# A change to a kernel

A Trainium2 kernel in raw Bass. Each change is traced through the code before it is run; then its result is given, and at the end why.

## The inputs

From the reference program:

~~~python
D_MODEL = 1024
BATCH = 1
SEQ = 512
DEPTH = 2
MIX_WIDTH = D_MODEL
A_WIDTH = MIX_WIDTH // 2
B_WIDTH = MIX_WIDTH - A_WIDTH
A_HEADS = 4
A_V_HEAD = A_WIDTH // A_HEADS
A_QK_HEAD = A_V_HEAD // 2
B_HEAD = 64
B_Q_HEADS = B_WIDTH // B_HEAD
B_KV_HEADS = 2
B_REP = B_Q_HEADS // B_KV_HEADS
GRID_W = 64
ROPE_THETA = 10000.0
NUM_BUCKETS = 32
MAX_DISTANCE = 128
Q_BLOCK = 128
EPS = 1e-6
SPLIT_SIZES = [A_WIDTH, A_WIDTH, A_WIDTH, A_WIDTH,
               B_WIDTH, B_KV_HEADS * B_HEAD, B_KV_HEADS * B_HEAD, B_WIDTH]
IN_COLS = sum(SPLIT_SIZES)
SPLIT_POINTS = [int(v) for v in np.cumsum(SPLIT_SIZES)[:-1]]
N_META = 16
BLOCK = 128
A_HEADS_2 = 8
A_HEAD_DIM = 64
IDX_HEADS = 8
IDX_DIM = 64
TOPK_MAX = 256
N_BUCKETS = 32
B_HEADS = 4
B_QK_DIM = 128
B_V_DIM = 256
ROPE_BASE = 10000.0
C_HEADS = 16
C_HEAD_DIM = 64
D_FF = 2816
CONV_WIDTH = 3
A_Q = A_HEADS_2 * A_HEAD_DIM
A_IQ = IDX_HEADS * IDX_DIM
B_QK = B_HEADS * B_QK_DIM
B_V = B_HEADS * B_V_DIM
EVEN_OUT = A_Q + B_V
def setup_inputs(seed=0):
    out = dict(first_inputs(seed))
    for name, value in second_inputs(seed + 1).items():
        if name != "x":
            out[name + "_2"] = value
    return out
def setup_inputs(seed=0):
    import zlib
    import numpy as np
    out = dict(_drawn_inputs(seed))
    spreads = {}
    factors = {'q_norm_g': 7.156,
     'k_norm_g': 6.982,
     'even_gn_gain_2': 3.692,
     'ffn_conv_b_2': 8.0,
     'rel_bias_2': 3.351}
    for name, (base, spread) in spreads.items():
        noise = np.random.default_rng([zlib.crc32(name.encode()), seed]).standard_normal(out[name].shape)
        drawn = base * np.exp(spread * noise) if base else spread * noise
        out[name] = __import__('jax').numpy.asarray(drawn.astype(out[name].dtype))
    for name, factor in factors.items():
        out[name] = (out[name] * factor).astype(out[name].dtype)
    return out
~~~

## The kernel

This version passes the check below. Parts that the changes do not touch are left out, as marked.

~~~python
import math
from contextlib import ExitStack
import numpy as np
import concourse.bass as bass
from concourse import mybir
F32 = mybir.dt.float32
F32R = mybir.dt.float32r
ACT = mybir.ActivationFunctionType
ALU = mybir.AluOpType
AX = mybir.AxisListType
P = 128
D = 1024
KD = D // P
SEQ = 512
# ... lines 15 to 22 left out
A_HEADS, A_DV, A_DQK = 4, 128, 64
# ... lines 24 to 40 left out
NEVER = -1e30
OUT_OF_RANKING = -3.0e38
# ... lines 43 to 49 left out
        self.sem, self.base = sem, COUNT_START
    def at(self, n):
        return self.base + n
def tables():
# ... lines 54 to 61 left out
    half = BUCKETS // 2
# ... lines 63 to 80 left out
    before = (n[:, None] < n[None, :]).astype(f)
    from_key_on = (n[:, None] >= n[None, :]).astype(f)
    flip = eye[::-1].copy()
    square = np.stack([eye, may_see, (may_see - 1) * f(-OUT_OF_RANKING), (may_see - 1) * f(-8 * NEVER), before,
# ... lines 85 to 89 left out
def open_core(nc, ctx, dram):
# ... lines 91 to 96 left out
    def sb(name, shape, dt=F32, side=None, into=ctx):
        tile = into.enter_context(nc.sbuf_tensor(own(name), shape, dt, side=side))
        if -(-4 * math.prod(shape[1:]) // ROW_UNIT) % 2:
            into.enter_context(nc.sbuf_tensor(own("row_pad"), [P, ROW_UNIT // 4], F32, side=side))
        return tile
    def ps(name, shape, into=ctx):
        return into.enter_context(nc.psum_tensor(own(name), shape, F32))
    def count(name):
        counter = Count(ctx.enter_context(nc.semaphore(name)))
        c.counters.append(counter)
        return counter
    c.sb, c.ps, c.count = sb, ps, count
    ctx.enter_context(nc.sbuf_tensor("right_pad", [P, ROW_UNIT // 4], F32, side="right"))
    c.hT = sb("hT", [P, KD, TOK])
    c.square = sb("square", [P, 7, P])
    c.eye, c.may_see, c.rank_mask, c.logit_mask, c.before, c.from_key_on, c.flip = (
        c.square[:, i, :] for i in range(7))
# ... lines 114 to 118 left out
    c.hi = [sb(f"panel_hi{j}", [P, PANEL], F32R) for j in range(2)]
    c.lo = [sb(f"panel_lo{j}", [P, PANEL], F32R) for j in range(2)]
    c.landed = [count(f"panel_landed{j}") for j in range(2)]
    c.hi_made, c.lo_made = count("panel_hi_made"), count("panel_lo_made")
    c.product_ready = count("product_ready")
# ... lines 124 to 131 left out
    c.squared = count("squared")
# ... lines 133 to 156 left out
    c.sum_added = count("sum_added")
    c.sums_ready = count("sums_ready")
    c.root_made = count("root_made")
    c.rstd_ready = count("rstd_ready")
# ... lines 161 to 181 left out
    c.rope_root = count("rope_root")
    c.rope_normed = count("rope_normed")
    c.rope_part = count("rope_part")
    c.rope_made = count("rope_made")
# ... lines 186 to 191 stand in the diff
    c.qk_hi = count("qk_hi")
    c.qk_lo = count("qk_lo")
    c.v_taken = count("v_taken")
# ... lines 195 to 224 left out
        count(name) for name in ("index_keys", "index_added", "rank_step", "bias_next", "bias_rest"))
# ... lines 226 to 229 left out
        count(name) for name in ("tables_landed", "lines_stored", "lines_repeated", "bias_landed"))
# ... lines 231 to 236 left out
    c.panels = Panels(c)
    return c
class Panels:
# ... lines 240 to 242 left out
        first = len(self.list)
# ... lines 244 to 251 left out
    def load(self, sp, g):
# ... lines 253 to 257 left out
        for out, src in seg.load(panel_view(self.c.raw[g % 2], product), i):
            sp.dma_start(out, src).then_inc(self.c.landed[g % 2].sem, 16)
    def hi(self, act, g):
        if g >= len(self.list):
            return
        c, product = self.c, self.list[g][0]
        used = product.chunks * product.cols
        act.wait_ge(c.landed[g % 2].sem, COUNT_START + self.landings[g])
        if g >= 2:
            act.wait_ge(c.product_ready.sem, COUNT_START + self.list[g - 2][3])
        act.activation(c.hi[g % 2][:, 0:used], c.raw[g % 2][:, 0:used], ACT.Copy).then_inc(c.hi_made.sem, 1)
    def lo(self, dve, g):
        if g >= len(self.list):
            return
        c, product = self.c, self.list[g][0]
        used = product.chunks * product.cols
        dve.wait_ge(c.hi_made.sem, COUNT_START + g + 1)
        dve.tensor_tensor(c.lo[g % 2][:, 0:used], c.raw[g % 2][:, 0:used], c.hi[g % 2][:, 0:used].bitcast(F32),
                          ALU.subtract).then_inc(c.lo_made.sem, 1)
    def hi_and_lo(self, dve, g):
# ... lines 278 to 280 left out
        dve.wait_ge(c.product_ready.sem, COUNT_START + self.list[g - 2][3])
# ... lines 282 to 287 left out
    def tiles_before(self, g):
        return self.list[g - 1][3] if g else 0
# ... lines 290 to 312 left out
        self.panels, self.load, self.tiles, self.take = panels, load, tiles, take
# ... lines 314 to 316 left out
        self.first = None
# ... lines 318 to 331 left out
def row_tile(pe, out, at, u, v, w_hi, w_lo, act_hi, act_lo, chunks, before_chunk=None, between=None):
# ... lines 333 to 348 left out
def product_stage(c, product, acts, split, ring, ahead, solo=False):
    nc, panels = c.nc, c.panels
    act_hi, act_lo = acts
    first = product.first
    n_panels = sum(s.panels for s in product.segments)
    n_tiles = sum(s.panels * len(s.tiles) for s in product.segments)
    tile_0 = panels.tiles_before(first)
    with ExitStack() as stage:
# ... lines 357 to 360 left out
        def take_tiles(who, eng, took, g):
            _, seg, i, _ = panels.list[g]
            at = panels.tiles_before(g) - tile_0
            for j in range(len(seg.tiles)):
                if who == "dve":
                    ahead.dve(eng, at + j - 1)
                if (who == "dve") if solo else ((at + j) % 2 == (0 if who == "act" else 1)):
                    eng.wait_ge(c.product_ready.sem, COUNT_START + tile_0 + at + j + 1)
                    seg.take(who, eng, i, j, psum[(at + j) % ring]).then_inc(took.sem, 1)
        with nc.Block() as block:
# ... lines 371 to 391 left out
            def _(pe):
                for g in range(first, first + n_panels):
                    _, seg, i, _ = panels.list[g]
                    w_hi, w_lo = panels.split(pe, g)
                    for j, tile in enumerate(seg.tiles):
# ... lines 397 to 407 left out
                        done.then_inc(c.product_ready.sem, 1)
    c.act_took.base += 0 if solo else (n_tiles + 1) // 2
    c.dve_took.base += n_tiles if solo else n_tiles // 2
class Side:
    BANKS = 0
    POOL_LOWS = ()
# ... lines 414 to 434 left out
def led_product_stage(c, product, src, tokens, gain, split, update=None, side=None, opened=False, total=None, summed=False, held=None,
                      spread=None):
    nc, panels = c.nc, c.panels
    first = product.first
    n_panels = sum(s.panels for s in product.segments)
    tile_0 = panels.tiles_before(first)
    kinds = [tile[0] for seg in product.segments for _ in range(seg.panels) for tile in seg.tiles]
    wide = "T" in kinds
    own = side.BANKS if side is not None else 0
    width = 2 if wide and tokens > SEQ else 1
# ... lines 445 to 455 left out
    doubled = padded and not wide
# ... lines 457 to 460 left out
    with ExitStack() as stage:
        tail = c.sb("tail_rows", [P, 256], into=stage) if doubled else None
        def acts_to(at):
            return sum(by_act(n) for n in range(at + 1))
        def last_tail(at):
# ... lines 466 to 472 stand in the diff
        psum = [banks[:, width * r:width * (r + 1), :] for r in range(ring if update is None else COLUMNS)]
        if update is not None:
# ... lines 475 to 480 stand in the diff
        def take_tiles(who, eng, took, g):
            _, seg, i, _ = panels.list[g]
            at = panels.tiles_before(g) - tile_0
            for j in range(len(seg.tiles)):
# ... lines 485 to 487 left out
                if is_tail(at + j) and who == "dve":
                    eng.wait_ge(c.tail_moved.sem, c.tail_moved.at(n))
                    eng.tensor_tensor(tail[0:rest], tail[0:rest], out[0:rest, 0, 0:256], ALU.add).then_inc(c.tail_added.sem, 1)
                if by_act(at + j) == (who == "act"):
                    eng.wait_ge(c.product_ready.sem, COUNT_START + tile_0 + at + j + 1)
# ... lines 493 to 501 left out
        with nc.Block() as block:
# ... lines 503 to 508 left out
                    if side is not None:
                        side.load_behind(sp, g - first)
            @block.scalar
# ... lines 512 to 525 stand in the diff
                    for k in range(KD):
                        norm.act_square(act, k)
# ... lines 528 to 538 stand in the diff
                        side.act(act, g - first)
            @block.vector
            def _(dve):
                chain = Chain(dve, c.dve_step)
                if not opened:
                    panels.lo(dve, first)
                for k in range(KD):
                    if update is not None:
                        update.dve_scale(dve, k)
                        if k:
                            parts.dve_lo(dve, k - 1)
                        update.dve_add(dve, k)
                    else:
                        parts.dve_lo(dve, k)
                if update is not None:
                    parts.dve_lo(dve, KD - 1)
                else:
                    panels.lo(dve, first + 1)
                if doubled:
                    dve.wait_ge(c.pool_step.sem, c.pool_step.at(1))
# ... lines 559 to 567 stand in the diff
                        side.dve(dve, g - first, chain)
            @block.gpsimd
            def _(pool):
                if padded:
# ... lines 572 to 579 stand in the diff
            @block.tensor
            def _(pe):
                if own:
                    stream(c, pe, free, 4)
                if padded:
                    pe.wait_ge(c.pool_step.sem, c.pool_step.at(2 if doubled else 3))
                def tile_at(at):
                    g = next(g for g in range(first, first + n_panels) if at < panels.tiles_before(g + 1) - tile_0)
                    _, seg, _, _ = panels.list[g]
                    return seg.tiles[at - panels.tiles_before(g) + tile_0], g
                def chunk(at, k):
                    tile, g = tile_at(at)
                    w_hi, w_lo = (panel_view(t[g % 2], product) for t in (c.hi, c.lo))
                    for x, (w, a) in enumerate(((w_hi, parts.hi), (w_hi, parts.lo), (w_lo, parts.hi))):
                        begin, end = k == 0 and x == 0, k == KD - 1 and x == 2
                        if tile[0] == "T":
                            done = pe.matmul(psum[at][:, 0, 0:tokens], tile[1](w, k), a[:, k, 0:tokens], start=begin, stop=end)
                        else:
                            _, t, u, v = tile
                            done = pe.matmul(psum[at][:, 0, 0:v - u], a[:, k, t * P:(t + 1) * P], w[:, k, u:v], start=begin, stop=end)
                    return done
                def open_by_chunk():
# ... lines 602 to 618 stand in the diff
                    pe.wait_ge(c.tail_doubled.sem, c.tail_doubled.at(1))
                    tail_tile(pe, psum[at], tile[1] * P, tile[2], tile[3], w_hi, w_lo, parts.hi,
                              product.chunks).then_inc(c.product_ready.sem, 1)
                if opening:
                    open_by_chunk()
                for g in range(first, first + n_panels):
                    _, seg, i, _ = panels.list[g]
                    w_hi, w_lo = panels.split(pe, g)
                    for j, tile in enumerate(seg.tiles):
                        at = panels.tiles_before(g) - tile_0 + j
                        if opening and at <= opening[-1]:
# ... lines 630 to 633 left out
                        if at == (ring if own else SUMS if wide else COLUMNS) and not own:
                            pe.wait_ge(c.root_made.sem, c.root_made.at(norm.roots))
                        before = None
                        if at == 0:
                            before = lambda k: parts.wait(pe, k)
                        between = side.between(pe, at) if side is not None else None
                        if wide and not opening and at == (1 if summed else 2 if own else 3):
# ... lines 641 to 648 left out
                        done.then_inc(c.product_ready.sem, 1)
# ... lines 650 to 662 left out
class Update:
    def __init__(self, c, x, mix):
        self.c, self.x, self.mix = c, x, mix
        self.room = ExitStack()
        self.spread = c.ps("update_spread", [P, SEQ], self.room)
    def dve_scale(self, dve, k):
        dve.tensor_tensor(self.mix[:, k, :], self.mix[:, k, :], self.spread[:], ALU.mult).then_inc(self.c.mix_spread.sem, 1)
    def dve_add(self, dve, k):
        c = self.c
        dve.wait_ge(c.mix_spread.sem, c.mix_spread.at(k + 1))
        dve.tensor_tensor(self.x[:, k, :], self.x[:, k, :], self.mix[:, k, :], ALU.add).then_inc(c.x_added.sem, 1)
    def wait(self, eng, k):
        eng.wait_ge(self.c.x_added.sem, self.c.x_added.at(k + 1))
# ... lines 676 to 679 left out
def out_normed_stage(c, product, acts, split, gain, update):
    nc, panels = c.nc, c.panels
    act_hi, act_lo = acts
    mix = update.mix
    first, RING = product.first, 3
    n_panels = sum(s.panels for s in product.segments)
    tile_0 = panels.tiles_before(first)
    with ExitStack() as stage:
        psum = [c.ps(f"product{r}", [P, 2, 512], stage) for r in range(RING)]
        sums = c.ps("mix_sums", [P, 512], stage)
        norm = Rstd(c, stage, lambda k: halves(psum[k % RING], SEQ), SEQ, columns=False, spread=update.spread, last_on_pe=True, shape=two)
        with nc.Block() as block:
# ... lines 692 to 696 left out
            def _(act):
                for k in range(KD):
# ... lines 699 to 701 left out
                    act.wait_ge(c.product_ready.sem, COUNT_START + tile_0 + k + 1)
# ... lines 703 to 715 left out
            def _(pe):
                for k in range(KD):
                    if k % 2 == 0:
                        w_hi, w_lo = panels.split(pe, first + k // 2)
                    pe.wait_ge(c.squared.sem, c.squared.at(k - RING + 1))
                    weight = product.segments[0].tiles[k % 2][1]
                    wide_tile(pe, psum[k % RING], weight, w_hi, w_lo, act_hi, act_lo, product.chunks, split
                              ).then_inc(c.product_ready.sem, 1)
                norm.pe_sums(pe, sums)
        norm.close()
def load_stage(c):
    nc, d = c.nc, c.dram
    with ExitStack() as stage:
# ... lines 729 to 740 left out
        with nc.Block() as block:
            @block.sync
            def _(sp):
                for line in c.lines:
                    line.load(sp)
                sp.dma_start(c.square[:], d["c_square"]).then_inc(c.load_done.sem, 16)
# ... lines 747 to 801 left out
            def _(act):
# ... lines 803 to 806 left out
                for k in range(KD):
                    act.wait_ge(c.turned.sem, c.turned.at(k + 1))
                    act.activation(c.hT[:, k, META:TOK], psum[k % 4][:], ACT.Copy).then_inc(c.turned_out.sem, 1)
# ... lines 810 to 830 left out
        self.parts = [(u, min(u + 512, table)) for u in range(0, table, 512)]
# ... lines 832 to 853 left out
def turn_stage(c, src, chunks, tiles, rows_of_last, plain=None, parts=None, scale=None, product=None):
    nc = c.nc
    tokens = (tiles - 1) * P + rows_of_last
# ... lines 857 to 905 left out
def output_stage(c, last):
# ... lines 907 to 909 left out
    with ExitStack() as stage:
        rows = [c.sb(f"out_rows{n}", [P, 512], into=stage) for n in range(UNITS)]
        root, rstd = (c.sb(f"out_{what}", [P, NB1], into=stage) for what in ("root", "rstd"))
        sums = c.ps("out_sums", [P, 512], stage)
# ... lines 914 to 962 left out
    at = lambda t, n: t[:, SEQ * n:SEQ * (n + 1)]
    keys, keys_low, query, query_low = [], [], [], []
    for side in (next_panel % 2, 1 - next_panel % 2):
        hi, lo = c.hi[side], c.lo[side]
# ... lines 967 to 972 left out
def diff_stage(c, cell, y, sliding, neg_lam, lines, late, parts, norm, spare):
    nc, panels = c.nc, c.panels
# ... lines 975 to 977 left out
    A, wide = A_HEADS, NB1 * P
    units = [(h, b) for h in range(A) for b in range(NB1)]
    U = len(units)
# ... lines 981 to 985 left out
    with ExitStack() as stage:
        at = lambda t, n: t[:, wide * n:wide * (n + 1)]
# ... lines 988 to 991 left out
        neg_max, total, inverse = (c.sb(name, [P, 2 * U], into=stage) for name in ("neg_max", "total", "inverse"))
# ... lines 993 to 999 left out
        with nc.Block() as block:
# ... lines 1001 to 1074 left out
            def _(pe):
# ... lines 1076 to 1092 left out
                def mix(n):
# ... lines 1094 to 1205 left out
def columns(weight, start, cols):
# ... lines 1207 to 1225 left out
    into = Product(c, KD, 256, [Segment(1, columns(weight_in, 0, 256), T_tiles(), spread_into(qk_tile, SEQ)),
                                Segment(3, columns(weight_in, 2048, 256), N_tiles(NB1), scaled_rows_into(rows, start=BQ)),
                                Segment(2, columns(weight_in, 256, 256), T_tiles(), spread_into(lambda p, j: qk_tile(p + 1, j), SEQ)),
                                Segment(2, columns(weight_in, 2816, 256), T_tiles(), spread_into(gate_tile, SEQ)),
                                Segment(1, columns(weight_in, 1024, 256), N_tiles(NB1), scaled_rows_into(rows, start=AV)),
                                Segment(2, columns(weight_in, 1536, 256), N_tiles(NB1), scaled_rows_into(rows, start=AG, func=ACT.Silu))])
# ... lines 1232 to 1247 left out
        n, half = self.HEADS * B_D, self.HEADS * B_D // 2
        self.qk = cell.rows[:, :, BQ:BQ + n]
        self.squares = [room[:, n * j:n * (j + 1)] for j in range(2)]
        self.parts = [[c.sb(f"rope_part{m}{j}", [P, half], into=stage)[:] for m in range(3)] + [room[:, 2 * n + half * j:2 * n + half * (j + 1)]]
                      for j in range(2)]
        self.gains = c.sb("rope_gains", [P, self.HEADS, B_D], into=stage)
        self.angles = c.sb("rope_angles", [P, NB1, 2, B_D // 2], into=stage)
        self.sums, self.root, self.rstd = (c.sb(f"rope_{what}", [P, NB1, self.HEADS], into=stage) for what in ("sums", "root", "rstd"))
# ... lines 1256 to 1341 left out
def heads_stage(c, layer, lam_init, cell, y, y_parts, out, out_product):
# ... lines 1343 to 1347 left out
    with ExitStack() as stage:
# ... lines 1349 to 1356 left out
        squares = [c.sb(f"subln_squares{j}", [P, A_HEADS * A_DV], into=stage) for j in range(2)]
        sums, log, rstd = (c.sb(f"subln_{what}", [P, NB1, A_HEADS], into=stage) for what in ("sums", "log", "rstd"))
# ... lines 1359 to 1376 left out
        with nc.Block() as block:
# ... lines 1378 to 1382 left out
            def _(pe):
# ... lines 1384 to 1417 left out
                def mix(h, t):
# ... lines 1419 to 1654 left out
def shared_first(shared):
    qk, y, spread = shared[:, 0:8 * SEQ], shared[:, 8 * SEQ:12 * SEQ], shared[:, 12 * SEQ:13 * SEQ]
    return (qk.rearrange("p (a n) -> p a n", a=8), y.rearrange("p (b n) -> p b n", b=NB1), spread,
            [shared[:, n * SEQ:(n + 1) * SEQ] for n in (13, 14)])
def first_layer(c, layer, cell, products, sliding, shared, update):
    x = c.hT[:, :, META:TOK]
    into, late, out = products
    lam_init = 0.8 - 0.6 * math.exp(-0.3 * layer)
    with ExitStack() as layer_tiles:
        cell.rows = c.sb("rows", [P, NB1, ROWS1], into=layer_tiles)
        cell.qk, y, spread, heads_out = shared_first(shared)
        cell.gate = c.sb("gate_columns", [P, KD // 2, SEQ], into=layer_tiles)
        neg_lam = c.sb("neg_lam", [P, 1], into=layer_tiles)
        with ExitStack() as held:
            with ExitStack() as stage:
                side = FirstSide(c, stage, layer, cell, y.rearrange("p b n -> p (b n)"), lam_init, neg_lam[:], sliding[:])
                parts, norm = led_product_stage(c, into, x, SEQ, layer, token_split(True), update, side, opened=True, held=held,
                                                spread=heads_out[0])
# ... lines 1673 to 1675 left out
        with ExitStack() as stage:
            y_parts = [c.sb(f"y_{n}", [P, KD, SEQ], F32R, into=stage) for n in ("hi", "lo")]
            heads_stage(c, layer, lam_init, cell, y, y_parts, heads_out, out)
            update = Update(c, x, cell.qk)
# ... lines 1680 to 1686 left out
def selected_stage(c, cell, mask, sliding, columns_bias, values, spare):
# ... lines 1688 to 1690 left out
    with ExitStack() as stage:
# ... lines 1692 to 1706 left out
        first = z[:, 1, Stick.BANK:Stick.BANK + META]
# ... lines 1708 to 1717 left out
        with nc.Block() as block:
# ... lines 1719 to 1725 left out
            def _(pe):
# ... lines 1727 to 1775 left out
                def mix(h, t):
# ... lines 1777 to 1793 left out
                for i in range(-1, H + 1):
                    ahead, behind = i + 1 < H, i >= 1
# ... lines 1796 to 2016 left out
def joined_product_stage(c, product, first, rest, parts, split, ahead):
    nc, panels = c.nc, c.panels
    FIRST, REST, RING = 4, 8, 2
    ORDER = [4, 5, 0, 6, 1, 7, 2, 8, 3, 9, 10, 11]
    opening = product.first
    n_panels = sum(s.panels for s in product.segments)
    tile_0 = panels.tiles_before(opening)
# ... lines 2024 to 2100 left out
class IndexSide(Side):
# ... lines 2102 to 2108 left out
    POOL_LOWS = (4, 5, 6, 7, 8)
# ... lines 2110 to 2123 left out
        first = self.PER_TILE * (at - self.FIRST_SCORED)
# ... lines 2125 to 2159 left out
        at, x, rows = self.place(b), seen(b), self.query[h % 4][:, (b - 1) * P:b * P]
# ... lines 2161 to 2213 left out
        before = 2 * n * r
# ... lines 2215 to 2285 left out
        heads, half = 2 * R_HEADS, R_DK // 2
        self.c, self.rows = c, rows
        y = shared_first(shared)[1]
        self.parts = [y[:, m, :].rearrange("p (h n) -> p h n", h=heads) for m in range(4)]
# ... lines 2290 to 2309 left out
def retention_stage(c, rows, y, next_panel):
# ... lines 2311 to 2315 left out
    with ExitStack() as stage:
# ... lines 2317 to 2333 left out
        with nc.Block() as block:
# ... lines 2335 to 2339 left out
            def _(pe):
# ... lines 2341 to 2361 left out
                def mix(h, b):
# ... lines 2363 to 2485 left out
def even_products(c, cell):
# ... lines 2487 to 2490 left out
    def take_index(dve, p, j, psum, norm):
        index, spread = halves(psum, TOK), two(norm.spread[:])
# ... lines 2493 to 2510 left out
def even_layer(c, cell, products, shared, update, ahead_stage):
    retention, selected, out = products
    split = token_split(False)
    with ExitStack() as layer:
        y = shared[:].rearrange("p (b n) -> p b n", b=NB2)
        norm = ExitStack()
        total = c.sb("even_total", [P, NB2 * P], side="right", into=norm)[:]
# ... lines 2518 to 2521 left out
        with ExitStack() as half:
            cell.qk = c.sb("qk", [P, 8, TOK], into=half)
            with ExitStack() as attention:
# ... lines 2525 to 2528 left out
                with ExitStack() as index:
# ... lines 2530 to 2532 left out
                    led_product_stage(c, selected, c.hT, TOK, 4, split, None, IndexSide(c, index, cell, score, best, spare), opened=True,
                                      total=total, summed=True)
# ... lines 2535 to 2539 left out
                parts = [c.sb(f"y_{n}", [P, 12, TOK], F32R, into=stage) for n in ("hi", "lo")]
# ... lines 2541 to 2550 left out
    into = Product(c, KD, 256, segments)
# ... lines 2552 to 2576 left out
        self.n, self.panel, self.kind, self.group, self.j, self.half = n, panel, kind, group, j, half
# ... lines 2578 to 2591 left out
def odd_stage(c, into, q, taken, ahead):
    nc, panels = c.nc, c.panels
    first = into.first
    tile_0 = panels.tiles_before(first)
    starts = block_starts(TOK)
    tiles = odd_tiles(first)
    H, GROUP, PER_GROUP = S_HEADS, 4, 13
# ... lines 2599 to 2618 left out
    with ExitStack() as stage:
        parts, norm = ahead.parts, ahead.norm
        norm.spread = c.sb("rstd_spread", [P, TOK], into=stage)
# ... lines 2622 to 2628 left out
        norm.squares = [soft[:, 0:TOK], soft[:, TOK:2 * TOK]]
# ... lines 2630 to 2639 left out
        sums = z[0][:].rearrange("p b n -> p (b n)")
# ... lines 2641 to 2661 left out
        with nc.Block() as block:
# ... lines 2663 to 2856 left out
            def _(pe):
# ... lines 2858 to 2864 left out
                def run(tile):
# ... lines 2866 to 2873 left out
                    for chunk in range(KD):
                        if tile.n == 0 and chunk >= AHEAD:
                            parts.wait(pe, chunk)
# ... lines 2877 to 2886 left out
                    done.then_inc(c.product_ready.sem, 1)
# ... lines 2888 to 2929 left out
                def mix(h):
# ... lines 2931 to 2934 left out
                    head = slice(64 * (h % GROUP), 64 * (h % GROUP) + 64)
# ... lines 2936 to 2979 left out
    into, out = products
    with ExitStack() as layer:
        q = [c.sb(f"q_{part}", [P, KD, TOK], F32R, into=layer) for part in ("hi", "lo")]
# ... lines 2983 to 2986 left out
def ahead_of_ffn(c, stage, layer):
    raised, *squares = (c.sb(name, [P, TOK], side="right", into=stage)[:] for name in ("raised0", "squares0", "squares1"))
    return Ahead(c, stage, 6 + layer, "right", raised, squares, False)
def ffn_products(c, layer):
# ... lines 2991 to 2993 left out
    for half in range(2):
        first = half * FF_HALF
        def load_inner(out, i, first=first):
            at = slice(P * (first + i), P * (first + i + 1))
            return [(out[:, :, 0:P], gate[:, :, at]), (out[:, :, P:2 * P], up[:, :, at])]
        def load_down(out, i, first=first):
            return [(out, down[:, first:first + FF_HALF, P * i:P * (i + 1)])]
        products.append(Product(c, KD, 256, [Segment(FF_HALF, load_inner, T_tiles(), None)], dmas=2))
        products.append(Product(c, FF_HALF, P, [Segment(KD, load_down, [("T", lambda w, k: w[:, k, :])], None)]))
# ... lines 3003 to 3017 stand in the diff
        self.spread = spread if not isinstance(spread, bool) else c.sb("rstd_spread", [P, tokens], into=stage) if spread else None
    def act_square(self, act, k):
# ... lines 3020 to 3025 stand in the diff
        if k == 0:
            pool.tensor_copy(total, self.squares[0]).then_inc(c.sum_added.sem, 1)
        else:
            pool.wait_ge(c.sum_added.sem, c.sum_added.at(self.pending + k))
            pool.tensor_tensor(total, total, self.squares[k % 2], ALU.add).then_inc(c.sum_added.sem, 1)
    def pe_sums(self, pe, sums, columns=None):
        c, parts = self.c, [(self.total, True, not self.last_on_pe)]
# ... lines 3033 to 3039 stand in the diff
            if self.spread is not None:
                for u in range(0, self.tokens, 512):
                    v = min(u + 512, self.tokens)
                    done = pe.matmul(sums[:, u:v], c.ones[:], square[:, u:v], start=start, stop=stop, skip_group_check=True)
        if self.staged:
            done.then_inc(c.sums_ready.sem, 1)
        if self.columns:
            for t, u in enumerate(self.starts):
                for square, start, stop in parts:
                    done = pe.matmul(columns[:, t:t + 1], square[:, u:u + P], c.ones[:, 0:1], start=start, stop=stop,
                                     skip_group_check=True)
        done.then_inc(c.sums_ready.sem, 1)
    def act_inverse(self, act, sums, columns=None):
        c, n = self.c, self.tiles
        wanted = [(self.spread[:], sums[:, 0:self.tokens])] if self.spread is not None else []
        if self.columns:
            wanted.append((self.rstd[:, 0:n], columns[:, 0:n]))
        for n, group in enumerate([[w] for w in wanted] if self.staged else [wanted]):
            act.wait_ge(c.sums_ready.sem, c.sums_ready.at(n + 1))
            for out, square in group:
                done = act.activation(out, square, ACT.Ln, scale=1.0 / D, bias=c.eps[:])
            done.then_inc(c.root_made.sem, 1)
            act.wait_ge(c.root_made.sem, c.root_made.at(n + 1))
            for out, _ in group:
                done = act.activation(out, out, ACT.Exp, scale=-0.5)
# ... lines 3065 to 3071 stand in the diff
    def __init__(self, c, stage, src, tokens, gain, room=None, side=None):
        self.c, self.src, self.gain, self.tokens, self.pending = c, src, gain, tokens, 0
        self.hi, self.lo = (c.sb(f"scaled_{n}", [P, KD, room or tokens], F32R, side, into=stage) for n in ("hi", "lo"))
    def act_hi(self, act, k):
        c = self.c
        act.activation(self.hi[:, k, 0:self.tokens], self.src[:, k, :], ACT.Copy,
                       scale=c.gains[:, self.gain, k:k + 1]).then_inc(c.norm_hi.sem, 1)
    def dve_lo(self, dve, k):
        c = self.c
        dve.wait_ge(c.norm_hi.sem, c.norm_hi.at(self.pending + k + 1))
        dve.scalar_tensor_tensor(out=self.lo[:, k, 0:self.tokens], in0=self.src[:, k, :], scalar=c.gains[:, self.gain, k:k + 1],
                                 in1=self.hi[:, k, 0:self.tokens].bitcast(F32), op0=ALU.mult,
                                 op1=ALU.subtract).then_inc(c.norm_used_dve.sem, 1)
    def wait(self, pe, k):
        pe.wait_ge(self.c.norm_used_dve.sem, self.c.norm_used_dve.at(k + 1))
# ... lines 3087 to 3090 left out
class Ahead:
    def __init__(self, c, stage, gain, side, total, squares, columns):
        self.c = c
        self.parts = Parts(c, stage, c.hT, TOK, gain, side=side)
        self.norm = Rstd(c, stage, lambda k: c.hT[:, k, :], TOK, squares=squares, total=total, columns=columns, spread=None, side=side)
    def behind(self, products):
        self.parts.pending = self.norm.pending = KD * products
# ... lines 3098 to 3107 left out
class LastNorm:
    def __init__(self, c, stage):
        self.c = c
        self.squares = [c.sb(f"last_squares{j}", [P, SEQ], into=stage) for j in range(2)]
        self.total = c.sb("last_total", [P, SEQ], into=stage)
    def act_square(self, act, j):
        c = self.c
        act.wait_ge(c.last_added.sem, c.last_added.at(j - 1))
        act.activation(self.squares[j % 2][:], c.hT[:, j, META:TOK], ACT.Square).then_inc(c.last_squared.sem, 1)
    def pool_add(self, pool, j):
        c = self.c
        pool.wait_ge(c.last_squared.sem, c.last_squared.at(j + 1))
        if j == 0:
            pool.tensor_copy(self.total[:], self.squares[0][:]).then_inc(c.last_added.sem, 1)
        else:
            pool.wait_ge(c.last_added.sem, c.last_added.at(j))
            pool.tensor_tensor(self.total[:], self.total[:], self.squares[j % 2][:], ALU.add).then_inc(c.last_added.sem, 1)
# ... lines 3125 to 3130 left out
def ffn_layer(c, layer, products, own, ahead=None, last=None):
    nc, panels = c.nc, c.panels
    first_token = META if last is not None else 0
    before, width = min(first_token, 2), TOK - first_token
# ... lines 3135 to 3146 left out
    first = products[0].first
    inner_of = [(half, i, first + half * per_half + i) for half in range(2) for i in range(FF_HALF)]
    tile_0 = panels.tiles_before(first)
    def tile_at(g, j):
        return panels.tiles_before(g) - tile_0 + j
    with ExitStack() as stage:
        norm, parts = own.norm, own.parts
        norm.spread = c.sb("rstd_spread", [P, TOK], into=stage)
# ... lines 3155 to 3162 left out
        sums = psum[3]
# ... lines 3164 to 3169 left out
        with nc.Block() as block:
# ... lines 3171 to 3207 left out
            def _(dve):
# ... lines 3209 to 3212 left out
                def take_up(n, g):
                    dve.wait_ge(c.product_ready.sem, COUNT_START + tile_0 + tile_at(g, 1) + 1)
# ... lines 3215 to 3217 left out
                for half in range(2):
                    for i in range(FF_HALF):
# ... lines 3220 to 3225 left out
                        else:
                            dve.wait_ge(c.rstd_ready.sem, c.rstd_ready.at(1))
                        x = conv[n % 2][:]
                        dve.wait_ge(c.product_ready.sem, COUNT_START + tile_0 + tile_at(g, 0) + 1)
                        dve.wait_ge(c.tap_made.sem, c.tap_made.at(n - 1))
                        dve.wait_ge(c.gate_convolved.sem, c.gate_convolved.at(n - 1))
                        dve.tensor_tensor(gated[n % 2][:, 2 - before:width + 2], taken(psum[tile_at(g, 0) % 4], gate_split),
                                          norm.spread[:, gate_split[0]:TOK], ALU.mult).then_inc(c.dve_took.sem, 1)
# ... lines 3234 to 3236 left out
                        dve.scalar_tensor_tensor(out=x, in0=gated[n % 2][:, 2:width + 2], scalar=taps(half, i)[2], in1=x,
                                                 op0=ALU.mult, op1=ALU.add).then_inc(c.gate_convolved.sem, 1)
                    take_up(half * FF_HALF + FF_HALF - 1, first + half * per_half + FF_HALF - 1)
                    for j in range(KD):
# ... lines 3241 to 3244 left out
                        dve.wait_ge(c.product_ready.sem, COUNT_START + tile_0 + tile_at(g, 0) + 1)
                        h = c.hT[:, j, first_token:TOK]
                        dve.tensor_tensor(h, h, taken(psum[tile_at(g, 0) % 4], split), ALU.add).then_inc(c.dve_took.sem, 1)
# ... lines 3248 to 3271 left out
            def _(pe):
                for half in range(2):
                    for i in range(FF_HALF):
                        g = first + half * per_half + i
                        w_hi, w_lo = panels.split(pe, g)
                        for j in range(2):
# ... lines 3278 to 3283 left out
                            wide_tile(pe, out, lambda w, k, j=j: w[:, k, P * j:P * (j + 1)], w_hi, w_lo, parts.hi, parts.lo, KD, tokens,
                                      (lambda k: parts.wait(pe, k) if k >= AHEAD else None) if t == 0 else None,
                                      (lambda slot: norm.pe_sums(pe, sums) if slot == FFN_SUMS_SLOT else None) if t == 1 else None
                                      ).then_inc(c.product_ready.sem, 1)
# ... lines 3288 to 3305 left out
def two_blocks(nc, dram):
    with ExitStack() as ctx:
# ... lines 3308 to 3318 left out
        with ExitStack() as blocks:
            shared = c.sb("shared", [P, NB2 * 1536], into=blocks)
            with ExitStack() as first_block:
                sliding = c.sb("sliding_bias", [P, A_HEADS, WIDE1], into=first_block)
                update = first_layer(c, 0, cells[0], first[0], sliding, shared, None)
                update = first_layer(c, 1, cells[1], first[1], sliding, shared, update)
# ... lines 3325 to 3355 left out
~~~

## The check

Each version is built for the chip and then run in the instruction-level simulator with its race detector on. The run must end, and the outputs must be finite and agree with the reference within bounds. A version can fail by a data race, a semaphore race, a deadlock, NaN or inf, wrong values, a read of memory that it has not written, or a refusal by the build. The simulator fills memory that was never written with NaN and refuses most reads of bytes that still belong to an earlier tile. The race detector takes semaphore waits and drains, with what follows from them, as order. Queue order serves between TensorE's matmuls and transposes, except in the row-tile case below; on another engine it does not order a compute instruction's write after an earlier compute instruction's read, whatever the distance. It also counts as data races, when nothing orders them, two engines on one PSUM bank and 32-partition quadrant, reads included; two matmuls from different row tiles of one tiling mode into one bank and quadrant; and two Pool instructions in which different Q7 cores both read or both write the same 16 partitions, the cores being counted from each operand's start partition. A wait on an engine's compute instruction covers its earlier compute instructions. Most reads of SBUF or PSUM bytes last written under another tensor's name are refused, padding included.

## Change 1, to the kernel above

~~~diff
--- before.py
+++ after.py
@@ -186,6 +186,7 @@
     c.dots_made = count("dots_made")
     c.powers_made = count("powers_made")
     c.x_added = count("x_added")
+    c.paired = count("paired")
     c.inner_made = count("inner_made")
     c.inner_hi = count("inner_hi")
     c.qk_taken = count("qk_taken")
@@ -466,7 +467,7 @@
             return max((n for n in range(at) if is_tail(n)), default=-1)
         norm = Rstd(c, stage, lambda k: src[:, k, :], tokens, squares=side.room_for_squares() if side is not None else None, total=total, whole=True,
                     spread=wide if spread is None else spread, side=None if held is None else "right", summed=summed, held=held,
-                    last_on_pe=wide and update is not None)
+                    tree=update.mix if update is not None else None)
         parts = Parts(c, stage if held is None else held, src, tokens, gain, room=whole, side=None if held is None else "right")
         last_split = first + n_panels - (1 if held is None else 0)
         banks = c.ps("product_banks", [P, 8 if update is None else COLUMNS, 512], stage)
@@ -475,6 +476,7 @@
             psum.append(update.spread[:].rearrange("p (b n) -> p b n", b=1))
         free = banks[:, 8 - own:8, :].rearrange("p b n -> p (b n)") if own else None
         sums, columns = (free[:, 0:tokens], free[:, 1016:1024]) if own else (psum[SUMS][:, 0, :], psum[COLUMNS][:, 0, 504:512])
+        split_ahead = first + (1 if update is None else 2)
         opening = () if update is None else (0, 1, 2, 3, 4, 5) if wide else (0, 1, 2, 3, 5, 6)
         if side is not None:
             side.first, side.banks = first, free
@@ -512,14 +514,18 @@
             def _(act):
                 if not opened:
                     panels.hi(act, first)
+                if update is not None:
+                    norm.act_extra(act)
                 for k in range(KD):
                     if update is not None:
                         update.wait(act, k)
                     parts.act_hi(act, k)
                     if update is not None and k:
-                        norm.act_square(act, k - 1)
+                        norm.act_tree_square(act, k - 1)
                 if update is not None:
-                    norm.act_square(act, KD - 1)
+                    norm.act_tree_square(act, KD - 1)
+                    if wide:
+                        panels.hi(act, first + 2)
                 elif summed:
                     panels.hi(act, first + 1)
                 else:
@@ -528,11 +534,13 @@
                         if k == 1:
                             panels.hi(act, first + 1)
                 norm.act_inverse(act, sums, columns)
+                if update is not None and not wide:
+                    panels.hi(act, first + 2)
                 act.wait_ge(c.rstd_ready.sem, c.rstd_ready.at(norm.roots))
                 for g in range(first, first + n_panels):
                     if side is not None:
                         side.act_first(act, g - first)
-                    if first < g < last_split:
+                    if split_ahead <= g < last_split:
                         panels.hi(act, g + 1)
                     take_tiles("act", act, c.act_took, g)
                     if side is not None:
@@ -559,9 +567,12 @@
                     dve.wait_ge(c.norm_used_dve.sem, c.norm_used_dve.at(KD))
                     dve.tensor_copy(parts.hi[:, :, tokens - rest + TAIL_LOW:tokens + TAIL_LOW],
                                     parts.lo[:, :, tokens - rest:tokens].bitcast(F32)).then_inc(c.tail_doubled.sem, 1)
-                dve.wait_ge(c.rstd_ready.sem, c.rstd_ready.at(1))
+                if update is not None:
+                    norm.dve_tree(dve)
+                    panels.lo(dve, first + 2)
+                dve.wait_ge(c.rstd_ready.sem, c.rstd_ready.at(norm.roots))
                 for g in range(first, first + n_panels):
-                    if first < g < last_split and (side is None or g + 1 - first not in side.POOL_LOWS):
+                    if split_ahead <= g < last_split and (side is None or g + 1 - first not in side.POOL_LOWS):
                         panels.lo(dve, g + 1)
                     take_tiles("dve", dve, c.dve_took, g)
                     if side is not None:
@@ -572,8 +583,8 @@
                     for t in (parts.hi[:, :, tokens:whole].bitcast(F32), norm.total[:, tokens:whole],
                               tail[:] if doubled else parts.lo[:, :, tokens:whole].bitcast(F32)):
                         pool.memset(t, 0.0).then_inc(c.pool_step.sem, 1)
-                if not summed:
-                    for k in range(norm.adds):
+                if not summed and update is None:
+                    for k in range(KD):
                         norm.pool_add(pool, k)
                 if side is not None:
                     side.pool(pool)
@@ -602,17 +613,27 @@
                     stream(c, pe, psum[SUMS][:, 0], 12, 1)
                     for g in (first, first + 1):
                         pe.wait_ge(c.lo_made.sem, COUNT_START + g + 1)
-                    for k in range(KD):
-                        parts.wait(pe, k)
-                        if k == KD - 1 and wide:
-                            norm.pe_sums(pe, sums, columns)
-                        for at in opening:
-                            if k == KD - 1 and at - 1 not in opening and at:
+                    in_first = panels.tiles_before(first + 1) - tile_0
+                    head, behind = ([at for at in opening if (at < in_first) == early] for early in (True, False))
+                    for k in range(KD + 1):
+                        if k < KD:
+                            parts.wait(pe, k)
+                            for at in head:
+                                done = chunk(at, k)
+                                if k == KD - 1:
+                                    done.then_inc(c.product_ready.sem, 1)
+                        if k == KD:
+                            if in_first - 1 not in head:
+                                whole_tile(in_first - 1)
+                            if wide:
                                 norm.pe_sums(pe, sums, columns)
-                                whole_tile(at - 1)
-                            done = chunk(at, k)
-                            if k == KD - 1:
-                                done.then_inc(c.product_ready.sem, 1)
+                        if k:
+                            for at in behind:
+                                done = chunk(at, k - 1)
+                                if k == KD:
+                                    done.then_inc(c.product_ready.sem, 1)
+                    if not wide:
+                        norm.pe_sums(pe, sums, columns)
                 def whole_tile(at):
                     tile, g = tile_at(at)
                     w_hi, w_lo = (panel_view(t[g % 2], product) for t in (c.hi, c.lo))
@@ -3003,15 +3024,19 @@
     return products
 class Rstd:
     def __init__(self, c, stage, src, tokens, squares=None, total=None, whole=False, columns=True, spread=True, last_on_pe=False,
-                 shape=lambda square: square, side=None, summed=False, held=None):
-        self.summed = summed
+                 shape=lambda square: square, side=None, summed=False, held=None, tree=None):
+        self.summed, self.tree = summed, tree
+        self.extra = tokens - SEQ if tree is not None else 0
+        if tree is not None:
+            squares, total = [], tree[:, 0, :] if total is None else total
+            self.extra_squares = c.sb("extra_squares", [P, KD, self.extra], into=stage) if self.extra else None
         self.c, self.src, self.tokens, self.last_on_pe, self.shape, self.columns = c, src, tokens, last_on_pe, shape, columns
         self.starts = list(range(0, tokens, P)) if whole else block_starts(tokens)
         self.tiles = len(self.starts)
         self.adds = KD - 1 if last_on_pe else KD
-        self.staged = columns and last_on_pe
+        self.staged = tree is not None and spread is not False
         self.roots = 2 if self.staged else 1
-        self.squares = squares or [c.sb(f"squares{j}", [P, tokens], into=stage)[:] for j in range(2)]
+        self.squares = squares if squares is not None else [c.sb(f"squares{j}", [P, tokens], into=stage)[:] for j in range(2)]
         self.total = c.sb("square_total", [P, self.tiles * P if whole else tokens], into=stage)[:] if total is None else total
         self.rstd = c.sb("rstd", [P, NB2], side=side, into=stage if held is None else held)
         self.pending = 0
@@ -3020,6 +3045,25 @@
         c = self.c
         act.wait_ge(c.sum_added.sem, c.sum_added.at(self.pending + k - 1))
         act.activation(self.shape(self.squares[k % 2]), self.src(k), ACT.Square).then_inc(c.squared.sem, 1)
+    def act_extra(self, act):
+        if self.extra:
+            act.activation(self.extra_squares[:], self.c.hT[:, :, 0:self.extra], ACT.Square).then_inc(self.c.squared.sem, 1)
+    def act_tree_square(self, act, k):
+        act.activation(self.tree[:, k, :], self.src(k)[:, self.extra:self.tokens], ACT.Square).then_inc(self.c.squared.sem, 1)
+    def dve_tree(self, dve):
+        c, extra = self.c, self.extra
+        each = 2 if extra else 1
+        dve.wait_ge(c.squared.sem, c.squared.at(KD + each - 1))
+        for n, half in enumerate((4, 2, 1)):
+            if n:
+                dve.wait_ge(c.paired.sem, c.paired.at(each * n))
+            a, b = self.tree[:, 0:half, :], self.tree[:, half:2 * half, :]
+            out = a if half > 1 else self.total[:, extra:self.tokens].rearrange("p (k n) -> p k n", k=1)
+            dve.tensor_tensor(out, a, b, ALU.add).then_inc(c.paired.sem, 1)
+            if extra:
+                a, b = self.extra_squares[:, 0:half, :], self.extra_squares[:, half:2 * half, :]
+                out = a if half > 1 else self.total[:, 0:extra].rearrange("p (k n) -> p k n", k=1)
+                dve.tensor_tensor(out, a, b, ALU.add).then_inc(c.paired.sem, 1)
     def pool_add(self, pool, k):
         c, total = self.c, self.total[:, 0:self.tokens]
         pool.wait_ge(c.squared.sem, c.squared.at(self.pending + k + 1))
@@ -3033,7 +3077,9 @@
         if self.last_on_pe:
             parts.append((self.squares[(KD - 1) % 2], False, True))
         for n, (square, start, stop) in enumerate(parts):
-            if n == 0:
+            if self.tree is not None:
+                pe.wait_ge(c.paired.sem, c.paired.at(6 if self.extra else 3))
+            elif n == 0:
                 pe.wait_ge(c.sum_added.sem, c.sum_added.at(0 if self.summed else self.adds))
             else:
                 pe.wait_ge(c.squared.sem, c.squared.at(KD))
@@ -3065,7 +3111,10 @@
             done.then_inc(c.rstd_ready.sem, 1)
     def close(self):
         c = self.c
-        squares = () if self.summed else ((c.squared, KD), (c.sum_added, self.adds))
+        if self.tree is not None:
+            squares = ((c.squared, KD + (1 if self.extra else 0)), (c.paired, 6 if self.extra else 3))
+        else:
+            squares = () if self.summed else ((c.squared, KD), (c.sum_added, self.adds))
         for counter, n in (*squares, (c.sums_ready, self.roots), (c.root_made, self.roots), (c.rstd_ready, self.roots)):
             counter.base += n
 class Parts:
~~~

### Trace

1. Hunks in order.
 - New semaphore counter `paired`.
 - `Rstd` in `led_product_stage` gets `tree=update.mix` in place of `last_on_pe`.
 - `split_ahead` is `first + 1` without an update and `first + 2` with one.
 - ACT: `act_extra`, `act_tree_square` into `mix`, and `panels.hi(first + 2)` hoisted ahead of the takes.
 - DVE: `dve_tree` and `panels.lo(first + 2)`; the `rstd_ready` wait goes from 1 to `norm.roots`.
 - Pool: `pool_add` only without an update.
 - PE: `open_by_chunk` split into `head` and `behind`, one chunk apart.
 - `Rstd`: `extra_squares` [P, 8, extra], `total` possibly `tree[:, 0, :]`, new `staged`, new `squares` test, new methods, new wait in `pe_sums`, new counts in `close`.

2. Which calls have a tree? Layer 0 and the `selected` stage pass `None`, so tree is off there. Layer 1 is wide with 512 tokens, so `extra` is 0. The even layer's retention stage works on `c.hT`, with tokens `TOK` = 528 if it matches its sibling, so `extra` is 16. Its call line is left out. `even_total` [P, NB2 * P] exists there, and the sibling call passes `summed=True` with `total=total`, so something earlier must fill it.

3. Does the ACT write into `mix` collide with DVE's use of it? `dve_scale(k)` writes `mix[:, k]`, and `dve_add(k)` reads it and increments `x_added`. ACT at k = 1 has passed `x_added.at(2)` and then writes `tree[:, 0]`, whose reader was add 0. At k = 4, `at(5)` covers add 3. The last square, chunk 7, follows `update.wait(act, 7)`, that is `at(8)`. The same waits order the read of `x`. Every write comes behind the matching read, by a semaphore.

4. The tree's counts. Wide: 8 squares, and DVE waits `squared.at(8 + 1 - 1)` = 8. Retention: `act_extra` plus 8 is 9, and the wait is `at(8 + 2 - 1)` = 9. Retention rounds: round 0 makes paired 2, round 1 waits for 2 and makes 4, round 2 waits for 4 and makes 6. PE waits for 6. Wide gives 1, 2, 3 and PE waits for 3. `close` adds 9 and 6, or 8 and 3. The tree's increments of each counter come from one engine, so no wait can be met by a mixture of them.

5. Are the tree's operands sound? Round 0 adds `tree[:, 0:4]` and `tree[:, 4:8]` into the first, an exact in-place operation. Round 1 reads 0:2 and 2:4, after a wait that covers both instructions of round 0. Round 2 writes `total[:, 16:528]` as [P, 1, 512] and `total[:, 0:16]` as [P, 1, 16], so all 528 columns are filled. In wide, `total` is `tree[:, 0, :]`, and the last add is in place. All are fp32 SBUF operands of equal shape, on partitions from 0. `extra_squares` is fully written by `act_extra` from `c.hT[:, :, 0:16]`, which `dve_add` (META onward) never touches.

6. Padding of `total`. Pool memsets `norm.total[:, tokens:whole]` as its second step, and PE waits `pool_step.at(2 if doubled else 3)` before any matmul that reads it. These bytes are disjoint from DVE's 0:528. PE's 128-column slices of the padded total therefore read written bytes.

7. In layer 1, `mix` and the new `cell.qk` are the same columns of `shared`. Can a take overwrite `total` while PE still reads it? `pe_sums` reads `total` twice: the spread group increments `sums_ready`, then the columns group does. ACT's inverse finishes root 2 only after `sums_ready.at(2)`. ACT already waited `rstd_ready.at(norm.roots)`; DVE waited only for 1, with which the columns matmuls could still be reading. The hunk raises DVE to `norm.roots` = 2, which closes it. Both use tensor `shared`, so the names agree.

8. `staged`: layer 1's spread is an access pattern, so it is True, as before. Retention passes no seen spread; with `wide` False it becomes False, one root. `out_normed_stage` has `columns=False` and no tree: False before and after. The `squares if squares is not None` test leaves explicit lists unchanged, and tree never indexes its empty list: `last_on_pe` is False there, and neither `act_square` nor `pool_add` is called with a tree.

9. PE opening, wide. Panel `first` has tiles 0, 1 and the next has 2 to 5 (`N_tiles(NB1)`). `in_first` = 2, `head` = [0, 1], `behind` = [2..5]. k = 0: head chunk 0. k = 4: head chunk 4, behind chunk 3. k = 7: head finishes with two increments. k = 8: `pe_sums`, then behind chunk 7 with four increments. `product_ready` goes up in tile order.

10. PE opening, retention. Opening is (0, 1, 2, 3, 5, 6), with tile 4 the tail, so `head` = [0..3], `in_first` = 5 and `behind` = [5, 6]. At k = 8, `whole_tile(4)` runs after tiles 0..3 have incremented and before 5 and 6 do. Order holds. It needs `tail_doubled`, which DVE produces before `dve_tree`. `pe_sums` then follows. No tile is skipped or repeated.

11. Could the hoisted `hi` deadlock? `panels.hi(first + 2)` waits for landed data and for `product_ready` of panel `first`. Wide: ACT reaches it after all `act_hi` and squares; PE finishes tiles 0, 1 from those and DVE's `dve_lo`, with no need of `paired`. DVE's tree needs only squares already issued. Then `pe_sums`, inverse and takes follow. Retention: ACT runs the inverse first; PE's `pe_sums` needs `paired`, which DVE makes before it waits in `panels.lo`. No cycle. The SP lines that load `first + 2` are left out, so whether `side.load_behind` stands in the way is not visible.

12. Are hi/lo slots safe and counts kept? `hi` waits for PE's use of `list[g - 2]`; `lo` waits `hi_made` g + 1, which carries that. The loop then starts at `first + 2` making `first + 3`, so each panel is split once. A `POOL_LOWS` entry of 2 would double it; the printed ones are empty or start at 4, while whether the other sides set their own is not shown.

13. PSUM. Sums and columns land in `psum[SUMS]` and `psum[COLUMNS]`, the latter being `update.spread`. DVE's reads of it end before `paired` is reached, which PE waits for. ACT's first inverse reads the sums bank while PE writes the columns bank, a different bank. In wide, behind tiles use banks 2 to 5. The Trainium skill's PSUM page forbids two engines on one bank and quadrant at once; nothing here does that.

14. Removed waits: Pool no longer waits for `squared`, so `side.pool` starts earlier. Its lines are left out. In the `summed` stage PE waits `sum_added.at(0)`, which no longer marks the writer of `total`. PE itself already waited `paired.at(6)` in the retention stage, on the same engine, so that read is ordered.

15. Space: with an update, two square buffers go (or fall unused) and at most 512 bytes per partition come in. Growth is not a concern.

16. Weighing: no printed line shows a fault. The riskiest access is DVE's take over `mix` while PE reads `total`; `c.rstd_ready.at(norm.roots)` closes it. What remains is unseen: the earlier start of `side.pool` and SP's load order. The forecast is a pass.

Verdict before the run: it passes the check (chance of passing: 83 in 100).

### Result

The version passed the check. It also gave the right result on a Trainium2 chip.

## Why change 1 passed

A near version failed with a data race:

~~~text
RaceCondition: Single-core race (core 0)
WRITE(shared) without proper synchronization with prior op READ(shared) which is PE instruction #1779, but this WRITE is only synchronized with PE instructions through #1778.
Prior Instruction I-4141 :  PE Matmult out=[dt.float32@update_spread_set+504:[[512, 128], [1, 1]]] in=[dt.float32@ones_set:[[128, 128], [1, 1]], dt.float32@shared_set:[[7680, 128], [1, 128]]] start_tensor_calc=True stop_tensor_calc=True tile_size=(128, 128) tile_position=(0, 0) 
[cut]
~~~

From that version to this one:

~~~diff
--- before.py
+++ after.py
@@ -571,5 +571,5 @@
                     norm.dve_tree(dve)
                     panels.lo(dve, first + 2)
-                dve.wait_ge(c.rstd_ready.sem, c.rstd_ready.at(1))
+                dve.wait_ge(c.rstd_ready.sem, c.rstd_ready.at(norm.roots))
                 for g in range(first, first + n_panels):
                     if split_ahead <= g < last_split and (side is None or g + 1 - first not in side.POOL_LOWS):
~~~

In layer 1 the tree puts its total in `tree[:, 0, :]`, which is `update.mix`: `cell.qk`, columns 0 to 511 of `shared`. The new layer's takes write `cell.qk` again. PE reads that total twice: one spread matmul, which increments `sums_ready`, then the columns matmuls, which increment it again.

Order comes from `dve.wait_ge(c.rstd_ready.sem, c.rstd_ready.at(norm.roots))`. There `norm.roots` is 2, and ACT's second root waits `sums_ready.at(2)`, behind every columns matmul.

The near version waited only for `rstd_ready.at(1)`, which reaches back to the first `sums_ready`. Its message fits: the unordered read, PE #1779, writes `update_spread_set+504`, the `columns` slice, reads 128 columns of `shared`, and order ended at #1778, likely the spread matmul. The writer's name is cut, but the one line that differs is a DVE wait, so the write comes behind that wait; likely it is a DVE take.

Before the change `at(1)` was enough: the total was a separate `square_total` tile, and the last square, which PE also read, lay in a separate `squares1` tile.

The deciding rule, from the check and the code: a wait covers only instructions up to the increment it waits for.

The trace in hindsight. Step 7 decided it: it asked whether a take could overwrite `total` while PE read it, named the columns matmuls as the late readers, and closed it with `norm.roots` = 2. The near run shows that reader and an unordered write to `shared`. 

Several steps rest on left-out lines: the retention call (2), SP's loads (11), other `POOL_LOWS` (12), the value of `SUMS` (13), `side.pool` (14), and `ROW_UNIT` for a possible `row_pad` beside the 512 bytes (15). For the first five the pass shows that they raised no fault in the check, not what the left-out lines hold; for the last it shows that the build found space, and does not confirm the byte count.

To carry over. When a change moves a reduction's result into a buffer that later stages overwrite, list every reader of it, and check that each writer's wait reaches past the last reader, not only past the one whose result it needs.
